# A change to a kernel

A Trainium2 kernel in raw Bass. Each change is traced through the code before it is run; then its result is given, and at the end why.

## The inputs

From the reference program:

~~~python
D_MODEL = 2048
BATCH = 1
SEQ = 256
DEPTH = 1
DEC_BATCH = 8
DEC_SEQ = 4
PAST_LEN = 256
PAGE_SIZE = 128
RW_HEADS = 16
RW_HEAD = 64
RW_WIDTH = RW_HEADS * RW_HEAD
D_DECAY_LORA = 96
D_AAA_LORA = 96
D_GATE_LORA = 128
RW_COLS = 3 * RW_WIDTH + D_DECAY_LORA + D_AAA_LORA + D_GATE_LORA
GN_EPS = 64e-5
ATT_HEADS = 8
KV_HEADS = 2
HEAD_DIM = 128
ATT_WIDTH = ATT_HEADS * HEAD_DIM
KV_WIDTH = KV_HEADS * HEAD_DIM
IDX_HEADS = 16
IDX_DIM = 64
IDX_W_SCALE = (IDX_HEADS * IDX_DIM) ** -0.5
TOPK_MAX = 256
Q_BLOCK = 128
ROPE_THETA = 10000.0
ATT_COLS = ATT_WIDTH + 2 * KV_WIDTH + IDX_HEADS * IDX_DIM + IDX_DIM + IDX_HEADS
GATE_COLS = 2 * D_MODEL
IN_COLS = RW_COLS + ATT_COLS + GATE_COLS
D_FF = 5632
CONV_W = 3
RMS_EPS = 1e-6
kernel_name = "rwkv7_dsa_gated_hybrid_step"
~~~

The reference program's inputs, by name, type and shape:

~~~text
x_prompt: float32 [1, 256, 2048]
x_sample: float32 [8, 4, 2048]
cache_k: float32 [1, 20, 128, 2, 128]
cache_v: float32 [1, 20, 128, 2, 128]
cache_kidx: float32 [1, 20, 128, 64]
state_wkv: float32 [1, 8, 16, 64, 64]
state_shift: float32 [1, 8, 3392]
state_conv: float32 [1, 8, 2, 5632]
page_table: int32 [8, 2]
norm1: float32 [1, 2048]
w_in: float32 [1, 2048, 10128]
rw_mu: float32 [1, 3392]
rw_w0: float32 [1, 1024]
rw_w2: float32 [1, 96, 1024]
rw_a0: float32 [1, 1024]
rw_a2: float32 [1, 96, 1024]
rw_g2: float32 [1, 128, 1024]
rw_k_k: float32 [1, 1024]
rw_k_a: float32 [1, 1024]
rw_r_k: float32 [1, 1024]
rw_lnx_w: float32 [1, 1024]
rw_lnx_b: float32 [1, 1024]
p_rw: float32 [1, 1024, 2048]
p_att: float32 [1, 1024, 2048]
w_o: float32 [1, 2048, 2048]
norm2: float32 [1, 2048]
w_up: float32 [1, 2048, 11264]
conv_w: float32 [1, 3, 5632]
conv_b: float32 [1, 5632]
w_down: float32 [1, 5632, 2048]
norm_f: float32 [2048]
~~~

## The kernel

This version passes the check below. Parts that the changes do not touch are left out, as marked.

~~~python
from contextlib import ExitStack
import numpy as np
import concourse.bass as bass
from concourse import mybir
F32 = mybir.dt.float32
F32R = mybir.dt.float32r
I32 = mybir.dt.int32
ALU = mybir.AluOpType
ACT = mybir.ActivationFunctionType
AX = mybir.AxisListType
P = 128
D_MODEL = 2048
SEQ = 256
DB, DS = 8, 4
NS = DB * DS
N = SEQ + NS
PAST = 256
PAGE = 128
HEADS_RW, HD = 16, 64
RW_WIDTH = HEADS_RW * HD
# ... lines 21 to 23 left out
AH, KVH, HDIM = 8, 2, 128
# ... lines 25 to 32 left out
KT = D_MODEL // P
FT = D_FF // P
RW_T = 27
ATT_T = 21
PAIRS = RW_WIDTH // P
E = 1 + SEQ + DB * (1 + DS)
TE = E - 1
T_LW, T_LA, T_LG = 24, 25, 26
T_Q, T_K, T_V, T_QI, T_KI = 27, 35, 37, 39, 47
FIRST_COLS = 24
# ... lines 43 to 45 left out
KEYS_S = PAST + DS
N_POOL = 20
BIGNEG = -1e30
MARK = -3e38
DK = 11
DU = FT // DK
# ... lines 52 to 54 left out
U_GATE = U_IN + RW_T + ATT_T
U_P = U_GATE + 2 * KT
U_O = U_P + KT
U_UP = U_O + KT
U_DOWN = U_UP + 2 * FT
def constants():
# ... lines 61 to 124 left out
    ks = np.arange(KEYS_S)
    a["causal_s"] = np.where(ks[None, :] <= PAST + (i % DS)[:, None], 0.0, BIGNEG)
# ... lines 127 to 129 left out
        ata[kx] = (o, v.shape[1])
        o += v.shape[1]
    return main, at, att, ata
MAIN_C, MAIN_AT, ATT_C, ATT_AT = constants()
ROPE_TILES = [T_KI] + [T_QI + i for i in range(8)] + [T_K, T_K + 1] + [T_Q + i for i in range(8)]
ATT_STEPS = [("sample", 0), (0, 0), (0, 1), (1, 0), (1, 1), ("sample", 1)]
# ... lines 136 to 142 stand in the diff
        self.eng, self.sem, self.n, self.base = eng, sem, 0, 0
    def mark(self, ins):
        ins.then_inc(self.sem, 1)
        self.n += 1
    def sync(self):
        self.eng.wait_ge(self.sem, self.base + self.n)
# ... lines 149 to 151 left out
    def repeat(self, count, per, body, first=0):
        start = self.base + self.n
        with self.eng.Fori(first, count) as i:
            self.base, self.n = i * per + (start - first * per), 0
            body(i)
            assert self.n == per, (self.n, per)
        self.base, self.n = start + (count - first) * per, 0
def rows_of(x):
    return x.rearrange("o p f -> (o p) f")
def step(x):
    return x.rearrange("p o f -> p (o f)")
# ... lines 163 to 168 left out
def build(nc, a, o):
# ... lines 170 to 173 left out
    def region(offset):
        def take(name, shape, dt=F32):
            t = nc.alloc_sbuf_tensor_at(name, shape, dt, offset=take.at)
            take.at += size_of(shape)
            assert take.at <= end, (name, take.at - end)
            return t
        take.at = offset
        return take
    m = region(start)
    MC = m("main_consts", [P, MAIN_C.shape[1]])
    PRM_ALL = m("pair_params_all", [P, PAIRS, NPRM])
    LMU = m("lora_mu", [P, 3])
    NORMS = m("norm_gains", [P, 3, KT])
    CONVP = m("conv_params", [P, FT, 4])
    PTAB = m("page_table", [1, 2 * DB], I32)
    WRAW = m("w_raw", [P, 2, KT, P])
    WHI = m("w_hi", [P, 2, KT, P], F32R)
    WLO = m("w_lo", [P, 2, KT, P], F32R)
    xn_at = m.at
    XN = m("x_split", [P, 2, KT, N], F32R)
    big = m.at
    m = region(big)
    XRAW = m("x_raw", [P, KT, N])
    SQ = m("squares", [P, 2, N])
    RSTD = m("rstd", [P, N])
    m = region(big)
    COLS = m("cols", [P, RW_T + ATT_T, E])
# ... lines 201 to 204 left out
    KC = m("k_cache", [P, 4, KVH, PAST])
    VC = m("v_cache", [P, 4, 2, KVH * HDIM])
# ... lines 207 to 210 left out
    QIS = m("qi_sample", [P, DB, 8, DS])
# ... lines 212 to 219 left out
    RELU = m("relu", [P, 2, 2 * SEQ + 16])
# ... lines 221 to 223 left out
    VTOK = m("v_tok", [P, 2, KVH * HDIM])
    m = region(big + (4 * (RW_T + 8) * E + 31) // 32 * 32)
    GATES = m("gates", [P, 2 * KT, N])
    r0 = m.at
    m = region(r0)
# ... lines 229 to 236 left out
    m = region(r0)
    PEXP = m("decay_exp", [P, 3, N])
    m = region(r0)
# ... lines 240 to 245 left out
    m = region(r0)
# ... lines 247 to 250 left out
    m = region(r_end)
# ... lines 252 to 268 left out
    TS = m("t_inv_s", [NS, 2, NS])
    L2S = m("l2_s", [NS, 2, NS])
    SPR = m("state_prod", [P, 2, NS])
    RS = m("rhs_s", [NS, P])
    US = m("u_s", [NS, P])
    PRM = m("pair_params", [P, NPRM])
# ... lines 275 to 280 stand in the diff
    HSQ = m("h_squares", [P, 2, N])
    HRSTD = m("h_rstd", [P, N])
    m = region(big)
    XF = m("act_split", [P, 2, FT, N], F32R)
    CPREV = m("conv_prev", [P, FT, 2 * DB])
    COUT = m("conv_out", [P, FT, 2 + 2 * DB])
    GX = m("gate_ext", [P, 2, GE])
    CV = m("conv", [P, 2, 2, CE])
    m = region(xn_at)
    H2 = m("h2", [P, KT, N])
    YO = m("y_out", [P, KT, N])
    m = region(big + size_of([P, 2 * FT, N]))
    FSQ = m("f_squares", [P, 2, N])
    FRSTD = m("f_rstd", [P, N])
    def cst(name, rows=P):
        off, w = MAIN_AT[name]
        return MC[0:rows, off:off + w]
# ... lines 298 to 300 left out
    ident, mean_ones, head_ones = cst("ident"), cst("mean_ones"), cst("head_ones")
# ... lines 302 to 308 left out
    with ExitStack() as ctx:
        BK = [ctx.enter_context(nc.psum_tensor(f"bank{i}", [P, 512], F32)) for i in range(8)]
        sems = {}
        def sem(name):
            if name not in sems:
                sems[name] = ctx.enter_context(nc.semaphore(name))
            return sems[name]
        block = ctx.enter_context(nc.Block())
        mm, tr = nc.tensor.matmul, nc.tensor.transpose
        actv = nc.scalar.activation
        V = nc.vector
        FORI_UP, FORI_P = FT // 2, KT // 4
        colsv = COLS[:].rearrange("p (g j) e -> p g j e", j=4)
        rwv = COLS[:, 0:24, :].rearrange("p (j h) e -> p j h e", j=3)
# ... lines 323 to 330 stand in the diff
                    sp.wait_ge(sem("w_split"), n - 1)
                dst = WRAW[:, slot, 0:kt, :].rearrange("p k c -> p (k c)")
                sp.dma_start(dst, src).then_inc(sem(f"w_in{slot}"), 16)
            def section(name, u0, count, per, kt=KT):
                src = a[name].rearrange("(g j) p f -> g j p f", j=per)
                def body(g):
                    for j in range(per):
                        one = src[g, j] if isinstance(g, int) else rows_of(src[bass.ds(g, 1), j])
                        load(g * per + (u0 + j), j % 2, one, kt)
                if u0 == 0:
                    body(0)
                with sp.Fori(1 if u0 == 0 else 0, count // per) as g:
# ... lines 343 to 345 left out
            section("w_p", U_P, KT, 4)
            section("w_o", U_O, KT, 4)
            section("w_up", U_UP, 2 * FT, 4)
            section("w_down", U_DOWN, KT * DU, 8, DK)
            sp.wait_ge(sem("att_out"), 16 * 4)
            sp.wait_ge(sem("sout_done"), 16 * PAIRS)
            sp.wait_ge(sem("stout_done"), 32 * PAIRS)
            sp.wait_ge(sem("out_done"), 16 * 5)
        def settle(eng):
            eng.wait_ge(sem("x_split"), 4)
# ... lines 356 to 359 left out
        def n_ge2(n):
            return not isinstance(n, int) or n >= 2
        def split_lo(eng, n, slot, kt=KT):
            eng.wait_ge(sem("w_hi"), n + 1)
            eng.tensor_tensor(WLO[:, slot, 0:kt], WRAW[:, slot, 0:kt], WHI[:, slot, 0:kt].bitcast(F32),
                             ALU.subtract).then_inc(sem("w_split"), 1)
        def split_hi(act, n, slot, kt=KT):
            act.wait_ge(sem(f"w_in{slot}"), unit_landed(n, slot))
            if n_ge2(n):
                act.wait_ge(sem("unit_done"), n - 1)
            actv(WHI[:, slot, 0:kt], WRAW[:, slot, 0:kt], ACT.Copy).then_inc(sem("w_hi"), 1)
        def unit_landed(n, slot):
# ... lines 372 to 402 stand in the diff
            made = [0]
            def fill(count):
                while count and made[0] < FIRST_COLS * KT:
                    j, k = divmod(made[0], KT)
                    todo = min(count, KT - k)
                    n = FIRST_COLS + j
                    if k == 0:
                        pe.wait_ge(sem("w_split"), n + 1)
                        pe.wait_ge(sem("unit_out"), n - 1)
                    ins = blocks(n, j % 2, range(k, k + todo), BK[j % 2][:, 0:N], XN, k == 0, k + todo == KT)
                    if k + todo == KT:
                        ins.then_inc(sem("unit_done"), 1)
                    made[0] += todo
                    count -= todo
            pe.wait_ge(sem("att_c_in"), 16)
            pe.wait_ge(sem("unit_out"), FIRST_COLS)
            pe.wait_ge(sem("slots"), 1)
            for i, t in enumerate(ROPE_TILES):
# ... lines 421 to 423 left out
                mm(BK[2 + i % 2][:, 0:TE], rot, COLS[:, t, 1:E], start=True, stop=True).then_inc(sem("rot"), 1)
                fill(FILL_ROPE)
            for qt in range(2):
                ins = tr(BK[4][:, qt * P:(qt + 1) * P], COLS[:, T_LW, 1 + qt * P:1 + (qt + 1) * P], ident)
            ins.then_inc(sem("wi_t"), 1)
            mm(BK[5][:, 0:NS], acst("sel_head"), samples(COLS[:, T_LW, 1 + SEQ:E], 5), start=True,
# ... lines 430 to 432 left out
            for c in range(4):
# ... lines 434 to 438 left out
                for b2 in range(2):
                    b = 2 * c + b2
                    for par in range(2):
                        r = slice(64 * par, 64 * par + 64)
# ... lines 443 to 445 left out
                        ins = mm(out[:, PAST:KEYS_S], q, COLS[r, T_KI, SEQ + DS * b:SEQ + DS * b + DS],
# ... lines 447 to 451 left out
            fill(FILL_TOPK_S)
            for n in range(4, 20):
                qt, i = divmod(n - 4, 8)
# ... lines 455 to 468 left out
            def sample_scores(half):
                pe.wait_ge(sem("bias_ready"), 1)
                pe.wait_ge(sem("q_grouped"), half + 1)
                pe.wait_ge(sem("kv_in"), 16 * 32 * (half + 1))
                mm(BK[7][:, 0:KEYS_S], acst("sel_query", NS)[:, half * P:(half + 1) * P], BIASS[:], start=True, stop=False,
                   skip_group_check=True)
                for b in range(4):
                    out = BK[7][32 * b:32 * b + 32]
                    for g in range(KVH):
# ... lines 478 to 480 left out
                        ins = mm(out[:, PAST:KEYS_S], q, COLS[:, T_K + g, c0:c0 + DS], start=False, stop=g == 1,
                                 skip_group_check=True)
# ... lines 483 to 555 left out
            def pair(it):
                pos = [0]
                def fill(count):
                    while count:
# ... lines 560 to 562 left out
                        if k == 0:
                            pe.wait_ge(sem("w_split"), n + 1)
                            pe.wait_ge(sem("unit_out"), n - 1)
                        ins = blocks(n, j % 2, range(k, k + todo), BK[j % 2][:, 0:N], XN, k == 0, k + todo == KT)
                        if k + todo == KT:
                            ins.then_inc(sem("unit_done"), 1)
# ... lines 569 to 572 left out
                pe.wait_ge(sem("pair_done"), v)
# ... lines 574 to 581 left out
                mm(BK[6][:, 0:N], LORA[:, 2, :], COLS[:, T_LG, 0:N], start=True, stop=True).then_inc(sem("g_mm"), 1)
# ... lines 583 to 673 left out
                def rhs_mm(c):
# ... lines 675 to 683 left out
                    for e, h in enumerate(halves):
                        mm(BK[7][h, c * CH:(c + 1) * CH], TOK[:, tt, 2 * P + e * 64:2 * P + e * 64 + 64],
                           MK[:, tt, e, P + 64 * (c % 2):P + 64 * (c % 2) + 64], start=False, stop=False,
                           skip_group_check=True)
# ... lines 688 to 695 left out
                def state_mm(c):
# ... lines 697 to 700 left out
                    for e, h in enumerate(halves):
                        ins = mm(BK[7][h, c * CH:(c + 1) * CH], UU[r, e * 64:e * 64 + 64],
                                 MB[r, tt, e, P + 64 * (c % 2):P + 64 * (c % 2) + 64], start=False, stop=True,
                                 skip_group_check=True)
# ... lines 705 to 717 left out
                mm(BK[2][0:NS, 0:P], SPR[:, 0, :], ident, start=True, stop=False, skip_group_check=True)
                for e in range(2):
                    ins = mm(BK[2][0:NS, e * 64:e * 64 + 64], MKS[:, e, 0:NS], TOKS[:, 2 * P + e * 64:2 * P + e * 64 + 64],
                             start=False, stop=True, skip_group_check=True)
# ... lines 722 to 737 left out
                for e, h in enumerate(halves):
# ... lines 739 to 744 left out
                for e, h in enumerate(halves):
                    mm(BK[7][h, SEQ:N], US[:, e * 64:e * 64 + 64], MBS[:, e, NS:2 * NS], start=True, stop=False,
                       skip_group_check=True)
                    mm(BK[7][h, SEQ:N], TOKS[:, 2 * P + e * 64:2 * P + e * 64 + 64], MKS[:, e, NS:2 * NS], start=False,
                       stop=True, skip_group_check=True)
# ... lines 750 to 762 left out
            with pe.Fori(0, PAIRS) as it:
                pair(it)
            def p_units(g):
                for j in range(4):
                    n = g * 4 + (U_P + j)
                    pe.wait_ge(sem("w_split"), n + 1)
# ... lines 769 to 778 stand in the diff
            def o_units(g):
                for j in range(4):
                    n = g * 4 + (U_O + j)
                    pe.wait_ge(sem("w_split"), n + 1)
# ... lines 783 to 801 stand in the diff
            pe.wait_ge(sem("act_split"), FT)
            pe.wait_ge(sem("up_out"), FT)
            def down_units(g):
                for j in range(2 * DU):
                    n = g * (2 * DU) + (U_DOWN + j)
                    tile, q = divmod(j, DU)
# ... lines 808 to 820 stand in the diff
                                   (LMU, "lora_mu", "lmu_in"), (AC, "att_c", "att_c_in"),
                                   (CONVP, "conv_params", "convp_in")):
# ... lines 823 to 842 stand in the diff
            def in_units(g):
                for j in range(4):
                    n = g * 4 + j
                    act.wait_ge(sem("unit_done"), n + 1)
                    if isinstance(g, int):
                        tile = COLS[:, FIRST_COLS + n, :]
                    else:
                        tile = step(colsv[:, bass.ds(g + FIRST_COLS // 4, 1), j, :])
                    unit_out(tile, j)
                    split_hi(act, n + 2, j % 2)
            def unit_out(tile, j):
                actv(tile[:, 1:1 + SEQ], BK[j % 2][:, 0:SEQ], ACT.Copy)
                actv(samples(tile[:, 1 + SEQ:E], 5), by_request(BK[j % 2][:, SEQ:N]), ACT.Copy).then_inc(sem("unit_out"), 1)
            in_units(0)
            with act.Fori(1, FIRST_COLS // 4) as g:
                in_units(g)
            made = [0, 0]
            def filled(count):
                made[0] = min(made[0] + count, FIRST_COLS * KT)
                while made[1] < made[0] // KT:
                    n = FIRST_COLS + made[1]
                    act.wait_ge(sem("unit_done"), n + 1)
                    unit_out(COLS[:, made[1], :], n % 2)
                    split_hi(act, n + 2, n % 2)
                    made[1] += 1
            filled(FILL_ROPE * len(ROPE_TILES))
            act.wait_ge(sem("roped"), len(ROPE_TILES))
            for g in range(KVH):
                actv(RT[:, g, 0:SEQ], COLS[:, T_V + g, 1:1 + SEQ], ACT.Copy)
                ins = actv(by_request(RT[:, g, SEQ:N]), samples(COLS[:, T_V + g, 1 + SEQ:E], 5), ACT.Copy)
# ... lines 873 to 875 left out
            act.dma_start(o["k"], COLS[:, T_K:T_K + KVH, 0:N]).then_inc(sem("att_out"), 16)
            act.dma_start(o["ki"], COLS[0:ID, T_KI, 0:N]).then_inc(sem("att_out"), 16)
# ... lines 878 to 882 left out
            filled(FILL_TOPK_S)
            for n in range(4, 20):
# ... lines 885 to 892 left out
                filled(FILL_DOTS)
            filled(FILL_TOPK)
            act.wait_ge(sem("v_t"), 1)
            act.wait_ge(sem("bias_ready"), 1)
            actv(VTOK[:].rearrange("p k f -> p (k f)"), BK[4][:], ACT.Copy).then_inc(sem("v_tok"), 1)
# ... lines 898 to 904 left out
            for n, (kind, which) in enumerate(ATT_STEPS):
# ... lines 906 to 920 left out
                if kind == "sample":
                    actv(PRT[:, 0:2 * P], BK[4][:, 0:2 * P], ACT.Copy)
                    actv(PRT[0:DS, 2 * P:3 * P], BK[4][0:DS, 2 * P:3 * P], ACT.Copy).then_inc(sem("p_sb"), 1)
                else:
                    actv(PRT[:, 0:512], BK[4][:], ACT.Copy).then_inc(sem("p_sb"), 1)
# ... lines 926 to 933 left out
                else:
                    actv(COLS[:, T_Q + 4 * which:T_Q + 4 * which + 4, kind * P:(kind + 1) * P],
                         BK[6][:].rearrange("p (r q) -> p r q", r=4), ACT.Copy).then_inc(sem("o_sb"), 1)
# ... lines 937 to 940 left out
            actv(COLS[0:LORA_W, T_LW, 0:N], RKV[0:LORA_W, 0, :], ACT.Tanh)
            actv(COLS[0:LORA_A, T_LA, 0:N], RKV[0:LORA_A, 1, :], ACT.Copy)
            actv(COLS[:, T_LG, 0:N], RKV[:, 2, :], ACT.Tanh, scale=0.5).then_inc(sem("lora_act"), 1)
            act.wait_ge(sem("att_out"), 4 * 16)
            def pair(it):
                v = it + 1
                halves = [slice(0, 64), slice(64, 128)]
                def stream(j):
                    n = it * 4 + (U_GATE + j)
                    act.wait_ge(sem("unit_done"), n + 1)
                    actv(step(gatesv[:, bass.ds(it, 1), j, :]), BK[j % 2][:, 0:N], ACT.Tanh,
                         scale=0.5).then_inc(sem("unit_out"), 1)
                    split_hi(act, n + 2, j % 2)
                act.wait_ge(sem("rkv"), v)
                actv(SQK[:], RKV[:, 1, :], ACT.Square, scale=PRM[:, PR_KK:PR_KK + 1]).then_inc(sem("kk_sq"), 1)
# ... lines 956 to 961 left out
                actv(step(rwv[:, 2, bass.ds(it, 1), 0:N]), BK[6][:, 0:N], ACT.Copy).then_inc(sem("g_sb"), 1)
# ... lines 963 to 969 left out
                actv(TOK[:, 0, :], BK[2][:, 0:3 * P], ACT.Copy)
                actv(TOK[:, 1, :], BK[3][:, 0:3 * P], ACT.Copy)
                actv(TOKS[:], BK[7][0:NS, 0:3 * P], ACT.Copy).then_inc(sem("tok_sb"), 1)
                stream(0)
                def evac(dst, bank, k):
                    act.wait_ge(sem("inv_mm"), v * 8 - 8 + k)
                    actv(dst[:].rearrange("p u f -> p (u f)"), BK[bank][:], ACT.Copy).then_inc(sem("inv_u"), 1)
# ... lines 977 to 984 left out
                for x in range(2):
                    src = BK[3][:, 0:DB * 2 * DS].rearrange("p (b x t) -> p x b t", b=DB, x=2)[:, x]
                    ins = actv(by_request(SPR[:, x, :]), src, ACT.Copy)
                ins.then_inc(sem("s0"), 1)
                act.wait_ge(sem("y_centred"), v)
                actv(YQ[:], YS[:], ACT.Square).then_inc(sem("y_sq"), 1)
                act.wait_ge(sem("y_var_sb"), v)
                actv(YQ[:], YQ[:], ACT.Sqrt).then_inc(sem("y_std"), 1)
# ... lines 993 to 1006 stand in the diff
                for j in range(4):
                    n = g * 4 + (U_P + j)
                    if isinstance(g, int):
                        dst = XM[:, 0, j, :]
                    else:
                        dst = step(xmv[:, 0, bass.ds(g, 1), j, :])
                    act.wait_ge(sem("unit_done"), n + 1)
                    split_hi(act, n + 2, j % 2)
                    act.wait_ge(sem("merge_sum"), g * 4 + (j + 1))
                    actv(dst, MG[:, 2 * (j % 2), :], ACT.Copy, scale=0.5).then_inc(sem("merge_hi"), 1)
# ... lines 1017 to 1035 stand in the diff
            def up_units(g):
                for j in range(2):
                    n = g * 4 + (U_UP + 2 * j)
                    act.wait_ge(sem("unit_done"), n + 1)
                    if not (isinstance(g, int)):
                        act.wait_ge(sem("conv_used"), g * 2 + (j - 1))
                    actv(GX[:, j, 2:2 + SEQ], BK[0][:, 0:SEQ], ACT.Copy)
                    actv(samples(GX[:, j, 2 + SEQ:GE], 6), by_request(BK[0][:, SEQ:N]), ACT.Copy).then_inc(sem("gate_out"), 1)
                    split_hi(act, n + 2, 0)
                    act.wait_ge(sem("conv_done"), g * 2 + (j + 1))
                    actv(CV[:, j, 1, :], CV[:, j, 0, :], ACT.Silu).then_inc(sem("silu"), 1)
                    split_hi(act, n + 3, 1)
                    act.wait_ge(sem("up_out"), g * 2 + (j + 1))
                    dst = XF[:, 0, j, :] if isinstance(g, int) else step(xfv[:, 0, bass.ds(g, 1), j, :])
                    actv(dst, CV[:, j, 0, 0:N], ACT.Copy).then_inc(sem("glu_hi"), 1)
            up_units(0)
            with act.Fori(1, FORI_UP) as g:
                up_units(g)
            act.wait_ge(sem("conv_done"), FT)
            act.dma_start(o["conv"], COUT[:]).then_inc(sem("out_done"), 16)
# ... lines 1056 to 1105 stand in the diff
            pool.dma_start(SIN[:], a["state_s"][0]).then_inc(sem("sin_in"), 16)
            def pair(it, last):
                v = it + 1
                n = it * 4 + U_GATE
                split_lo(pool, n + 2, 0)
                if not last:
                    pool.wait_ge(sem("g_mm"), v)
                    pool.dma_start(LORA[:], rows3(a["lora"][bass.ds(it + 1, 1)])).then_inc(sem("lora_in"), 16)
                split_lo(pool, n + 3, 1)
                split_lo(pool, n + 4, 0)
                pool.wait_ge(sem("state_s_done"), v)
                dst = a_or(o["wkv_s"], it)
                pool.dma_start(dst, SIN[:]).then_inc(sem("sout_done"), 16)
                pool.wait_ge(sem("state"), v * 5)
                for e, h in enumerate((slice(0, 64), slice(64, 128))):
                    pool.dma_start(a_or(o["wkv_p"], it)[h, :], STT[h, h]).then_inc(sem("stout_done"), 16)
                split_lo(pool, n + 5, 1)
                pool.wait_ge(sem("sout_done"), v * 16)
                if not last:
                    pool.dma_start(SIN[:], rows3(a["state_s"][bass.ds(it + 1, 1)])).then_inc(sem("sin_in"), 16)
                pool.wait_ge(sem("stout_done"), v * 32)
                if not last:
                    pool.tensor_tensor(STT[:], ident, ident, ALU.subtract).then_inc(sem("state"), 1)
            def rows3(x):
                return x.rearrange("o p a b -> (o p) a b")
            def a_or(x, it):
                if isinstance(it, int):
                    return x[it]
                x = x[bass.ds(it, 1)]
                return rows3(x) if len(x.shape) == 4 else rows_of(x)
            with pool.Fori(0, PAIRS - 1) as it:
                pair(it, False)
            pair(PAIRS - 1, True)
        @block.vector
        def _(dve):
            st = Steps(dve, sem("dve_step"))
            dve.wait_ge(sem("norms_in"), 16)
            def norm(k, rstd, src, dst, gain, split):
                dve.wait_ge(sem("norm_sq_used"), KT * (k + 1))
# ... lines 1145 to 1162 stand in the diff
            V.memset(COLS[:, RW_T:, 1 + SEQ:E:5], 0.0)
# ... lines 1164 to 1169 stand in the diff
            in_units(0)
            with dve.Fori(1, FIRST_COLS // 4) as g:
                in_units(g)
            dve.wait_ge(sem("att_c_in"), 16)
            for i, t in enumerate(ROPE_TILES):
                kind = "head" if t < T_V else "idx"
                dve.wait_ge(sem("rot"), i + 1)
                V.tensor_tensor(RT[:, 0, :], BK[2 + i % 2][:, 0:TE], acst("sin_" + kind), ALU.mult).then_inc(sem("rot_used"), 1)
                st.done(V.tensor_tensor(RT[:, 1, :], COLS[:, t, 1:E], acst("cos_" + kind), ALU.mult))
                dve.wait_ge(sem("rot_used"), i + 1)
                st.mark(V.tensor_tensor(COLS[:, t, 0:SEQ], RT[:, 0, 0:SEQ], RT[:, 1, 0:SEQ], ALU.add))
                if T_QI <= t < T_KI:
                    dst = QIS[:, :, t - T_QI, :]
                else:
                    dst = by_request(COLS[:, t, SEQ:N])
                V.tensor_tensor(dst, samples(RT[:, 0, SEQ:TE], 5), samples(RT[:, 1, SEQ:TE], 5),
# ... lines 1186 to 1209 left out
            for n in range(4, 20):
                qt, i = divmod(n - 4, 8)
                dve.wait_ge(sem("relu"), n + 1)
                for par in range(2):
                    src = RELU[:, n % 2, par * SEQ:(par + 1) * SEQ]
                    w = WI[:, qt, 2 * i + par:2 * i + par + 1]
                    base = ACC[:, qt, :] if i or par else acst("causal")[:, qt * SEQ:(qt + 1) * SEQ]
                    ins = V.scalar_tensor_tensor(ACC[:, qt, :], src, w, base, ALU.mult, ALU.add)
# ... lines 1218 to 1265 left out
            V.tensor_copy(SHO[:, :, 1:1 + DB], COLS[:, 0:RW_T, SEQ + 5:E:5]).then_inc(sem("shift_out"), 1)
# ... lines 1267 to 1278 left out
            mix(COLS[:, T_LW:T_LG + 1, :], RKV, LMU).then_inc(sem("lora_mix"), 1)
# ... lines 1280 to 1282 left out
            V.tensor_scalar(PRM_ALL[:, :, PR_A0H], PRM_ALL[:, :, PR_A0H], 0.5, None, ALU.mult).then_inc(sem("pair_done"), 1)
            dve.wait_ge(sem("pair_done"), 1)
            def pair(it):
# ... lines 1286 to 1291 left out
                src = rwv[:, :, bass.ds(it, 1), :].rearrange("p j o e -> p (j o) e")
                mix(src, RKV, PRM).then_inc(sem("rkv"), 1)
# ... lines 1294 to 1321 left out
                V.tensor_tensor(step(rwv[:, 1, bass.ds(it, 1), 0:N]), BK[4][:, 0:N], v_, ALU.mult).then_inc(sem("bonus"), 1)
# ... lines 1323 to 1401 left out
                for e in range(2):
                    for dst, val in ((UM, US[:, e * HD:(e + 1) * HD]), (VM, TOKS[:, 2 * P + e * HD:2 * P + (e + 1) * HD])):
                        ins = V.tensor_tensor(dst[:, e, :].rearrange("p (b f) -> p b f", b=DB), spread(val, 1, [NS, DB, HD]),
# ... lines 1405 to 1422 left out
                V.scalar_tensor_tensor(YS[:], BK[3][:, 0:N], -1.0 / HD, YS[:], ALU.mult, ALU.add).then_inc(sem("y_centred"), 1)
# ... lines 1424 to 1427 left out
                st.done(V.tensor_tensor(YS[:], YS[:], YQ[:], ALU.mult))
                st.done(V.tensor_scalar(YS[:], YS[:], prm(PR_LW), prm(PR_LB), ALU.mult, ALU.add))
                st.done(V.tensor_tensor(YS[:], YS[:], step(rwv[:, 1, bass.ds(it, 1), 0:N]), ALU.add))
                dve.wait_ge(sem("g_sb"), v)
                V.tensor_tensor(step(rwv[:, 0, bass.ds(it, 1), 0:N]), YS[:], step(rwv[:, 2, bass.ds(it, 1), 0:N]),
# ... lines 1433 to 1446 stand in the diff
                    m1 = g * 4 + (j + 1)
                    b, s0 = 2 * (j % 2), 2 * (j % 2)
                    if isinstance(g, int):
                        ga, gb, hi, lo = GATES[:, j, :], GATES[:, KT + j, :], XM[:, 0, j, :], XM[:, 1, j, :]
                    else:
                        ga, gb = step(gatesv[:, bass.ds(g, 1), j, :]), step(gatesv[:, bass.ds(g + KT // 4, 1), j, :])
                        hi, lo = (step(xmv[:, x, bass.ds(g, 1), j, :]) for x in range(2))
                    dve.wait_ge(sem("unit_done"), n + 1)
                    if not (isinstance(g, int) and j < 2):
# ... lines 1456 to 1460 left out
                    split_lo(dve, n + 2, j % 2)
                    dve.wait_ge(sem("merge_hi"), m1)
                    V.scalar_tensor_tensor(lo, MG[:, s0, :], 0.5, hi.bitcast(F32), ALU.mult, ALU.subtract).then_inc(sem("merged"), 1)
            p_units(0)
            with dve.Fori(1, FORI_P) as g:
                p_units(g)
            def o_units(g):
                for j in range(4):
                    n = g * 4 + (U_O + j)
                    t = H[:, j, :] if isinstance(g, int) else step(hv[:, bass.ds(g, 1), j, :])
# ... lines 1471 to 1481 stand in the diff
            dve.wait_ge(sem("convp_in"), 16)
            xfv = XF[:].rearrange("p x (g j) n -> p x g j n", j=2)
            cpv = CPREV[:].rearrange("p (g j) n -> p g j n", j=2)
            cov = COUT[:].rearrange("p (g j) n -> p g j n", j=2)
            cfv = CONVP[:].rearrange("p (g j) n -> p g j n", j=2)
            def up_pair(g, j):
                n = g * 4 + (U_UP + 2 * j)
                p1 = g * 2 + (j + 1)
                if isinstance(g, int):
                    prev, out, cf, hi, lo = CPREV[:, j, :], COUT[:, j, :], CONVP[:, j, :], XF[:, 0, j, :], XF[:, 1, j, :]
                else:
                    prev, out, cf = (step(x[:, bass.ds(g, 1), j, :]) for x in (cpv, cov, cfv))
                    hi, lo = (step(xfv[:, x, bass.ds(g, 1), j, :]) for x in range(2))
# ... lines 1495 to 1504 left out
                split_lo(dve, n + 2, 0)
                dve.wait_ge(sem("silu"), p1)
                dve.wait_ge(sem("unit_done"), n + 2)
# ... lines 1508 to 1511 left out
                split_lo(dve, n + 3, 1)
                dve.wait_ge(sem("glu_hi"), p1)
                V.tensor_tensor(lo, c[:, 0:N], hi.bitcast(F32), ALU.subtract).then_inc(sem("act_split"), 1)
# ... lines 1515 to 1517 left out
            st.repeat(FORI_UP, UP_STEPS, lambda g: (up_pair(g, 0), up_pair(g, 1)), first=1)
            dve.wait_ge(sem("h_back"), 16)
            h2v = H2[:].rearrange("p (g j) n -> p g j n", j=2)
            def down_units(g, count=2 * DU):
                for j in range(2 * DU):
                    n = g * (2 * DU) + (U_DOWN + j)
                    tile, q = divmod(j, DU)
                    if q == DU - 1:
                        dve.wait_ge(sem("unit_done"), n + 1)
                        t = H2[:, 2 * g + tile, :] if isinstance(g, int) else step(h2v[:, bass.ds(g, 1), tile, :])
                        V.tensor_tensor(t, t, BK[tile][:, 0:N], ALU.add).then_inc(sem("down_out"), 1)
                    if j < count:
                        split_lo(dve, n + 2, j % 2, DK)
            with dve.Fori(0, KT // 2 - 1) as g:
                down_units(g)
            down_units(KT // 2 - 1, 2 * DU - 2)
            norm(2, FRSTD, H2, YO, 2, False)
def units(w, tiles=None):
# ... lines 1536 to 1617 left out
~~~

## The check

Each version is built for the chip and then run in the instruction-level simulator with its race detector on. The run must end, and the outputs must be finite and agree with the reference within bounds. A version can fail by a data race, a semaphore race, a deadlock, NaN or inf, wrong values, a read of memory that it has not written, or a refusal by the build. The simulator fills memory that was never written with NaN and refuses most reads of bytes that still belong to an earlier tile.

## Change 1, to the kernel above

~~~diff
--- before.py
+++ after.py
@@ -136,7 +136,7 @@
 PAIR_STEPS = 20
 UP_STEPS = 6
 POOL_LOADS_FROM = 13
-FILL_ROPE, FILL_TOPK_S, FILL_DOTS, FILL_TOPK, FILL_SCORES, FILL_SOFTMAX, FILL_P_T = 4, 24, 2, 64, 8, 8, 10
+FILL_ROPE, FILL_TOPK_S, FILL_DOTS, FILL_TOPK, FILL_SCORES, FILL_SOFTMAX, FILL_P_T = 4,24,2,64,8,8,10
 (PR_MUR, PR_MUK, PR_MUV, PR_A0H, PR_KK, PR_KA, PR_RK, PR_LW, PR_LB, NPRM) = range(10)
 class Steps:
     def __init__(self, eng, sem):
@@ -275,6 +275,8 @@
     PC = m("chunk_decay", [P, NCH + DB])
     m = region(big)
     XM = m("merged_split", [P, 2, KT, N], F32R)
+    m = region(big)
+    HN = m("h_normed", [P, KT, N])
     m = region(r0)
     H = m("h", [P, KT, N])
     MG = m("merge_tmp", [P, 4, N])
@@ -323,8 +325,10 @@
         gatesv = GATES[:].rearrange("p (g j) n -> p g j n", j=4)
         @block.sync
         def _(sp):
-            sp.dma_start(XRAW[:], a["x"]).then_inc(sem("x_in"), 16)
-            sp.dma_start(MC[:], a["main_c"]).then_inc(sem("main_c_in"), 16)
+            for i in range(4):
+                sp.dma_start(XRAW[:, 4 * i:4 * i + 4, :], a["x"][:, 4 * i:4 * i + 4, :]).then_inc(sem(f"x_in{i}"), 16)
+                if i == 0:
+                    sp.dma_start(MC[:], a["main_c"]).then_inc(sem("main_c_in"), 16)
             sp.dma_start(NORMS[:], a["norms"]).then_inc(sem("norms_in"), 16)
             def load(n, slot, src, kt=KT):
                 if not isinstance(n, int) or n >= 2:
@@ -372,31 +376,30 @@
             return (n - slot) * 8 + 16
         @block.tensor
         def _(pe):
-            def norm_sum(k, squares):
-                for t in range(KT):
-                    pe.wait_ge(sem("norm_sq"), KT * k + t + 1)
-                    mm(BK[2][:, 0:N], mean_ones, squares[:, t % 2, :], start=t == 0,
-                       stop=t == KT - 1).then_inc(sem("norm_sq_used"), 1)
-            def blocks(n, slot, ks, out, rhs, first=True, last=True, kt=KT):
+            def norm_sum(k, t, slot, squares):
+                pe.wait_ge(sem("norm_sq"), t + (KT * k + 1))
+                mm(BK[2][:, 0:N], mean_ones, squares[:, slot, :], start=isinstance(t, int) and t == 0, stop=True,
+                   skip_group_check=True).then_inc(sem("norm_sq_used"), 1)
+            def blocks(n, slot, ks, out, rhs, first=True, last=True, k_from=0, split_from=None):
                 for k in ks:
-                    hi, lo, w, wl = rhs[:, 0, k0(k, rhs)], rhs[:, 1, k0(k, rhs)], WHI[:, slot, k], WLO[:, slot, k]
+                    if split_from is not None and k % 4 == 0:
+                        pe.wait_ge(sem("x_split"), split_from + k // 4 + 1)
+                    hi, lo, w, wl = rhs[:, 0, k_from + k], rhs[:, 1, k_from + k], WHI[:, slot, k], WLO[:, slot, k]
                     mm(out, wl, hi, start=first and k == ks[0], stop=False, skip_group_check=True)
                     mm(out, w, lo, start=False, stop=False, skip_group_check=True)
                     ins = mm(out, w, hi, start=False, stop=last and k == ks[-1], skip_group_check=True)
                 return ins
-            koff = [0]
-            def k0(k, rhs):
-                return k + koff[0]
             pe.wait_ge(sem("main_c_in"), 16)
-            norm_sum(0, SQ)
-            pe.wait_ge(sem("x_split"), 4)
+            for t in range(KT):
+                norm_sum(0, t, t % 2, SQ)
             def in_units(g):
                 for j in range(4):
                     n = g * 4 + j
                     pe.wait_ge(sem("w_split"), n + 1)
                     if n_ge2(n):
                         pe.wait_ge(sem("unit_out"), n - 1)
-                    blocks(n, j % 2, range(KT), BK[j % 2][:, 0:N], XN).then_inc(sem("unit_done"), 1)
+                    blocks(n, j % 2, range(KT), BK[j % 2][:, 0:N], XN,
+                           split_from=0 if isinstance(g, int) and j == 0 else None).then_inc(sem("unit_done"), 1)
             in_units(0)
             with pe.Fori(1, FIRST_COLS // 4) as g:
                 in_units(g)
@@ -769,10 +772,14 @@
                     if not (isinstance(g, int) and j < 2):
                         pe.wait_ge(sem("p_out"), g * 4 + (j - 1))
                     b = 2 * (j % 2)
-                    blocks(n, j % 2, range(0, 8), BK[b][:, 0:N], XN)
-                    blocks(n, j % 2, range(8, 16), BK[b + 1][:, 0:N], XN).then_inc(sem("unit_done"), 1)
+                    if isinstance(g, int) and j == 0:
+                        pe.wait_ge(sem("o_split"), 1)
+                    blocks(n, j % 2, range(8, 16), BK[b + 1][:, 0:N], XN)
+                    if isinstance(g, int) and j == 0:
+                        pe.wait_ge(sem("o_split"), 2)
+                    blocks(n, j % 2, range(0, 8), BK[b][:, 0:N], XN).then_inc(sem("unit_done"), 1)
             pe.wait_ge(sem("unit_out"), U_P)
-            pe.wait_ge(sem("o_split"), 4)
+            pe.wait_ge(sem("y_centred"), PAIRS)
             p_units(0)
             with pe.Fori(1, FORI_P) as g:
                 p_units(g)
@@ -783,19 +790,21 @@
                     if not (isinstance(g, int) and j < 2):
                         pe.wait_ge(sem("h_sum"), g * 4 + (j - 1))
                     blocks(n, j % 2, range(KT), BK[j % 2][:, 0:N], XM).then_inc(sem("unit_done"), 1)
+                    if not (isinstance(g, int) and j == 0):
+                        norm_sum(1, g * 4 + (j - 1), (j - 1) % 2, HSQ)
             pe.wait_ge(sem("merged"), KT)
             o_units(0)
             with pe.Fori(1, FORI_P) as g:
                 o_units(g)
-            norm_sum(1, HSQ)
-            pe.wait_ge(sem("x_split"), 8)
+            norm_sum(1, KT - 1, (KT - 1) % 2, HSQ)
             def up_units(g):
                 for j in range(4):
                     n = g * 4 + (U_UP + j)
                     pe.wait_ge(sem("w_split"), n + 1)
                     if not (isinstance(g, int) and j < 2):
                         pe.wait_ge(sem("up_out" if j % 2 else "gate_out"), g * 2 + (j // 2))
-                    blocks(n, j % 2, range(KT), BK[j % 2][:, 0:N], XN).then_inc(sem("unit_done"), 1)
+                    blocks(n, j % 2, range(KT), BK[j % 2][:, 0:N], XN,
+                           split_from=4 if isinstance(g, int) and j == 0 else None).then_inc(sem("unit_done"), 1)
             up_units(0)
             with pe.Fori(1, FORI_UP) as g:
                 up_units(g)
@@ -808,13 +817,14 @@
                     pe.wait_ge(sem("w_split"), n + 1)
                     if q == 0 and not isinstance(g, int):
                         pe.wait_ge(sem("down_out"), g * 2 + (tile - 1))
-                    koff[0] = q * DK
-                    blocks(n, j % 2, range(DK), BK[tile][:, 0:N], XF, q == 0, q == DU - 1).then_inc(sem("unit_done"), 1)
-                koff[0] = 0
+                    blocks(n, j % 2, range(DK), BK[tile][:, 0:N], XF, q == 0, q == DU - 1,
+                           k_from=q * DK).then_inc(sem("unit_done"), 1)
+                    if q == 1 and not (isinstance(g, int) and tile == 0):
+                        norm_sum(2, g * 2 + (tile - 1), (tile - 1) % 2, FSQ)
             down_units(0)
             with pe.Fori(1, KT // 2) as g:
                 down_units(g)
-            norm_sum(2, FSQ)
+            norm_sum(2, KT - 1, (KT - 1) % 2, FSQ)
         @block.scalar
         def _(act):
             for dst, src, name in ((SHP, "shift_prev", "shp_in"), (PRM_ALL, "pair_params", "prm_in"),
@@ -823,20 +833,24 @@
                 if dst is not SHP and dst is not AC:
                     act.dma_start(dst[:], a[src]).then_inc(sem(name), 16)
             for t in range(KT):
-                act.wait_ge(sem("x_in"), 16)
+                if t % 4 == 0:
+                    act.wait_ge(sem(f"x_in{t // 4}"), 16)
                 if t >= 2:
                     act.wait_ge(sem("norm_sq_used"), t - 1)
                 actv(SQ[:, t % 2, :], XRAW[:, t, :], ACT.Square).then_inc(sem("norm_sq"), 1)
-            def norm_tail(k, rstd, tiles, split):
+            def norm_root(k, rstd):
                 act.wait_ge(sem("norm_ms"), k + 1)
                 actv(rstd[:], rstd[:], ACT.Sqrt).then_inc(sem("norm_rms"), 1)
-                if split:
-                    for i in range(4):
-                        act.wait_ge(sem("normed"), 4 * k + i + 1)
-                        actv(XN[:, 0, 4 * i:4 * i + 4, :], tiles[:, 4 * i:4 * i + 4, :], ACT.Copy).then_inc(sem("x_hi"), 1)
+            def norm_hi(k, tiles, i):
+                act.wait_ge(sem("normed"), 4 * k + i + 1)
+                actv(XN[:, 0, 4 * i:4 * i + 4, :], tiles[:, 4 * i:4 * i + 4, :], ACT.Copy).then_inc(sem("x_hi"), 1)
+            norm_root(0, RSTD)
             split_hi(act, 0, 0)
+            norm_hi(0, XRAW, 0)
+            norm_hi(0, XRAW, 1)
             split_hi(act, 1, 1)
-            norm_tail(0, RSTD, XRAW, True)
+            norm_hi(0, XRAW, 2)
+            norm_hi(0, XRAW, 3)
             act.wait_ge(sem("x_split"), 4)
             act.dma_start(SHP[:], a["shift_prev"]).then_inc(sem("shp_in"), 16)
             act.dma_start(AC[:], a["att_c"]).then_inc(sem("att_c_in"), 16)
@@ -993,14 +1007,14 @@
                 stream(3)
             with act.Fori(0, PAIRS) as it:
                 pair(it)
+            act.wait_ge(sem("unit_done"), U_P)
+            actv(XN[:, 0, 8:16, :], COLS[:, T_Q:T_Q + 8, 0:N], ACT.Copy).then_inc(sem("o_hi"), 1)
             act.wait_ge(sem("pair_done"), 1 + PAIRS)
+            actv(XN[:, 0, 0:8, :], COLS[:, 0:8, 0:N], ACT.Copy).then_inc(sem("o_hi"), 1)
             act.wait_ge(sem("sout_done"), 16 * PAIRS)
             act.wait_ge(sem("stout_done"), 32 * PAIRS)
             act.dma_start(H[:], a["x"]).then_inc(sem("h_in"), 16)
-            act.wait_ge(sem("pair_done"), 1 + PAIRS)
-            actv(XN[:, 0, 0:8, :], COLS[:, 0:8, 0:N], ACT.Copy).then_inc(sem("o_hi"), 1)
-            actv(XN[:, 0, 8:16, :], COLS[:, T_Q:T_Q + 8, 0:N], ACT.Copy).then_inc(sem("o_hi"), 1)
-            act.wait_ge(sem("o_split"), 4)
+            act.wait_ge(sem("o_split"), 2)
             xmv = XM[:].rearrange("p x (g j) n -> p x g j n", j=4)
             hv = H[:].rearrange("p (g j) n -> p g j n", j=4)
             def p_units(g):
@@ -1017,19 +1031,23 @@
             p_units(0)
             with act.Fori(1, FORI_P) as g:
                 p_units(g)
+            def square(k, t, src, dst):
+                if not (isinstance(t, int) and t < 2):
+                    act.wait_ge(sem("norm_sq_used"), t + (KT * k - 1))
+                actv(dst, src, ACT.Square).then_inc(sem("norm_sq"), 1)
             def o_units(g):
                 for j in range(4):
                     split_hi(act, g * 4 + (U_O + j + 2), j % 2)
+                    act.wait_ge(sem("h_sum"), g * 4 + (j + 1))
+                    square(1, g * 4 + j, H[:, j, :] if isinstance(g, int) else step(hv[:, bass.ds(g, 1), j, :]), HSQ[:, j % 2, :])
             o_units(0)
             with act.Fori(1, FORI_P) as g:
                 o_units(g)
             act.wait_ge(sem("h_sum"), KT)
             act.dma_start(h_spill, H[:].rearrange("p k n -> p (k n)")).then_inc(sem("h_spilled"), 16)
-            for t in range(KT):
-                if t >= 2:
-                    act.wait_ge(sem("norm_sq_used"), KT + t - 1)
-                actv(HSQ[:, t % 2, :], H[:, t, :], ACT.Square).then_inc(sem("norm_sq"), 1)
-            norm_tail(1, HRSTD, H, True)
+            norm_root(1, HRSTD)
+            for i in range(4):
+                norm_hi(1, HN, i)
             act.wait_ge(sem("x_split"), 8)
             act.dma_start(CPREV[:], a["conv_prev"]).then_inc(sem("cprev_in"), 16)
             xfv = XF[:].rearrange("p x (g j) n -> p x g j n", j=2)
@@ -1056,50 +1074,55 @@
             act.wait_ge(sem("h_spilled"), 16)
             act.wait_ge(sem("unit_done"), U_DOWN)
             act.dma_start(H2[:].rearrange("p k n -> p (k n)"), h_spill).then_inc(sem("h_back"), 16)
+            h2v = H2[:].rearrange("p (g j) n -> p g j n", j=2)
             def down_units(g, count=2 * DU):
-                for j in range(count):
-                    split_hi(act, g * (2 * DU) + (U_DOWN + j + 2), j % 2, DK)
-            with act.Fori(0, KT // 2 - 1) as g:
+                for j in range(2 * DU):
+                    tile, q = divmod(j, DU)
+                    if j < count:
+                        split_hi(act, g * (2 * DU) + (U_DOWN + j + 2), j % 2, DK)
+                    if q == DU - 1:
+                        act.wait_ge(sem("down_out"), g * 2 + (tile + 1))
+                        t = H2[:, 2 * g + tile, :] if isinstance(g, int) else step(h2v[:, bass.ds(g, 1), tile, :])
+                        square(2, g * 2 + tile, t, FSQ[:, tile, :])
+            down_units(0)
+            with act.Fori(1, KT // 2 - 1) as g:
                 down_units(g)
             down_units(KT // 2 - 1, 2 * DU - 2)
-            act.wait_ge(sem("down_out"), KT)
-            for t in range(KT):
-                if t >= 2:
-                    act.wait_ge(sem("norm_sq_used"), 2 * KT + t - 1)
-                actv(FSQ[:, t % 2, :], H2[:, t, :], ACT.Square).then_inc(sem("norm_sq"), 1)
-            norm_tail(2, FRSTD, None, False)
+            norm_root(2, FRSTD)
             for i in range(4):
                 act.wait_ge(sem("normed"), 8 + i + 1)
                 act.dma_start(o["y"][:, 4 * i:4 * i + 4, :], YO[:, 4 * i:4 * i + 4, :]).then_inc(sem("out_done"), 16)
         @block.gpsimd
         def _(pool):
             pool.dma_start(PTAB[:], a["page_table"]).then_inc(sem("ptab_in"), 16)
+            split_lo(pool, 0, 0)
+            split_lo(pool, 1, 1)
             pool.wait_ge(sem("ptab_in"), 16)
             pool.wait_ge(sem("x_split"), 4)
-            def load_kv(b):
-                for j in range(2):
-                    i = 2 * b + j
-                    page = pool.value_load(PTAB[0:1, i:i + 1], min_val=0, max_val=N_POOL - 1)
-                    keys = slice(j * PAGE, (j + 1) * PAGE)
-                    for g in range(KVH):
-                        pool.dma_start(KC[:, b % 4, g, keys], rows_of(a["cache_k"][bass.ds(page, 1), g])).then_inc(sem("kv_in"), 16)
-                        pool.dma_start(VC[:, b % 4, j, g * P:(g + 1) * P],
-                                       rows_of(a["cache_v"][bass.ds(page, 1), g])).then_inc(sem("kv_in"), 16)
+            def load_kv(b, j):
+                i = 2 * b + j
+                page = pool.value_load(PTAB[0:1, i:i + 1], min_val=0, max_val=N_POOL - 1)
+                keys = slice(j * PAGE, (j + 1) * PAGE)
+                for g in range(KVH):
+                    pool.dma_start(KC[:, b % 4, g, keys], rows_of(a["cache_k"][bass.ds(page, 1), g])).then_inc(sem("kv_in"), 16)
+                    pool.dma_start(VC[:, b % 4, j, g * P:(g + 1) * P],
+                                   rows_of(a["cache_v"][bass.ds(page, 1), g])).then_inc(sem("kv_in"), 16)
             for b in range(DB):
                 for j in range(2):
                     page = pool.value_load(PTAB[0:1, 2 * b + j:2 * b + j + 1], min_val=0, max_val=N_POOL - 1)
                     for par in range(2):
                         pool.dma_start(KIC[64 * par:64 * par + 64, b, j * PAGE:(j + 1) * PAGE],
                                        rows_of(a["cache_kidx"][bass.ds(page, 1)])).then_inc(sem("ki_in"), 16)
-            for b in range(4):
-                load_kv(b)
+            for i in range(8):
+                load_kv(i // 2, i % 2)
+            pool.wait_ge(sem("w_split"), FIRST_COLS + 2)
             for n in range(FIRST_COLS + 2, U_GATE + 2):
                 split_lo(pool, n, n % 2)
                 late = n - FIRST_COLS - POOL_LOADS_FROM
-                if late >= 0 and late < 4:
+                if late >= 0 and late < 8:
                     if late == 0:
                         pool.wait_ge(sem("pv"), 1)
-                    load_kv(4 + late)
+                    load_kv(4 + late // 2, late % 2)
             pool.wait_ge(sem("pair_done"), 1)
             pool.memset(STT[:], 0.0).then_inc(sem("state"), 1)
             pool.dma_start(LORA[:], a["lora"][0]).then_inc(sem("lora_in"), 16)
@@ -1145,18 +1168,17 @@
                 V.tensor_scalar(rstd[:], BK[2][:, 0:N], RMS_EPS, None, ALU.add).then_inc(sem("norm_ms"), 1)
                 dve.wait_ge(sem("norm_rms"), k + 1)
                 st.done(V.reciprocal(rstd[:], rstd[:]))
-                for t in range(KT):
-                    ins = V.scalar_tensor_tensor(dst[:, t, :], src[:, t, :], NORMS[:, k, t:t + 1], rstd[:], ALU.mult, ALU.mult)
-                    if t % 4 == 3:
+                for i in range(5):
+                    if i < 4:
+                        for t in range(4 * i, 4 * i + 4):
+                            ins = V.scalar_tensor_tensor(dst[:, t, :], src[:, t, :], NORMS[:, k, t:t + 1], rstd[:],
+                                                         ALU.mult, ALU.mult)
                         ins.then_inc(sem("normed"), 1)
-                if split:
-                    for i in range(4):
-                        q = slice(4 * i, 4 * i + 4)
-                        dve.wait_ge(sem("x_hi"), 4 * k + i + 1)
+                    if split and i:
+                        q = slice(4 * i - 4, 4 * i)
+                        dve.wait_ge(sem("x_hi"), 4 * k + i)
                         V.tensor_tensor(XN[:, 1, q, :], dst[:, q, :], XN[:, 0, q, :].bitcast(F32),
                                         ALU.subtract).then_inc(sem("x_split"), 1)
-            split_lo(dve, 0, 0)
-            split_lo(dve, 1, 1)
             norm(0, RSTD, XRAW, XRAW, 0, True)
             dve.wait_ge(sem("x_split"), 4)
             V.memset(COLS[:, :, 0:1], 0.0)
@@ -1164,6 +1186,7 @@
             dve.wait_ge(sem("shp_in"), 16)
             V.tensor_copy(COLS[:, 0:RW_T, 1 + SEQ:E:5], SHP[:]).then_inc(sem("slots"), 1)
             V.memset(QZ[:].rearrange("p g b h t -> p (g b h t)"), 0.0)
+            dve.wait_ge(sem("w_split"), 2)
             def in_units(g):
                 for j in range(4):
                     split_lo(dve, g * 4 + (j + 2), j % 2)
@@ -1433,14 +1456,13 @@
                                 ALU.mult).then_inc(sem("pair_done"), 1)
             st.repeat(PAIRS, PAIR_STEPS, pair)
             dve.wait_ge(sem("pair_done"), 1 + PAIRS)
-            for i, t in ((0, 0), (1, T_Q)):
+            for i, (x, t) in enumerate(((8, T_Q), (0, 0))):
                 dve.wait_ge(sem("o_hi"), i + 1)
-                V.tensor_tensor(XN[:, 1, 8 * i:8 * i + 8, :], COLS[:, t:t + 8, 0:N], XN[:, 0, 8 * i:8 * i + 8, :].bitcast(F32),
-                                ALU.subtract).then_inc(sem("o_split"), 2)
+                V.tensor_tensor(XN[:, 1, x:x + 8, :], COLS[:, t:t + 8, 0:N], XN[:, 0, x:x + 8, :].bitcast(F32),
+                                ALU.subtract).then_inc(sem("o_split"), 1)
             dve.wait_ge(sem("w_split"), U_P + 2)
             xmv = XM[:].rearrange("p x (g j) n -> p x g j n", j=4)
             hv = H[:].rearrange("p (g j) n -> p g j n", j=4)
-            dve.wait_ge(sem("h_in"), 16)
             def p_units(g):
                 for j in range(4):
                     n = g * 4 + (U_P + j)
@@ -1471,11 +1493,12 @@
                     dve.wait_ge(sem("unit_done"), n + 1)
                     V.tensor_tensor(t, t, BK[j % 2][:, 0:N], ALU.add).then_inc(sem("h_sum"), 1)
                     split_lo(dve, n + 2, j % 2)
+            dve.wait_ge(sem("h_in"), 16)
             o_units(0)
             with dve.Fori(1, FORI_P) as g:
                 o_units(g)
+            norm(1, HRSTD, H, HN, 1, True)
             dve.wait_ge(sem("h_spilled"), 16)
-            norm(1, HRSTD, H, H, 1, True)
             dve.wait_ge(sem("x_split"), 8)
             V.memset(GX[:, :, 0:2], 0.0)
             dve.wait_ge(sem("cprev_in"), 16)
~~~

### Trace

1. Hunks in order.
 - FILL line: spacing only.
 - `HN` is new at `big`, over `XM`.
 - The `XRAW` load becomes four DMAs on `x_in0..3`.
 - `norm_sum` handles one tile per call in BK[2]; `blocks` gains `k_from` and `split_from`; the bulk `x_split` waits go.
 - `p_units`: halves swapped, with waits on `o_split` 1 and 2 and on `y_centred`.
 - `o_units` and `down_units`: `norm_sum` interleaved.
 - ScalarE: `norm_root`, `norm_hi`, `square`; `o_hi` comes earlier and in the other order; the H load follows it.
 - Pool: units 0 and 1 of `split_lo`; `load_kv(b, j)`; a wait on `w_split` 26.
 - VectorE: norm loop staggered; `o_split` +1 twice; the `h_in` wait moves to before `o_units`; norm 1 writes `HN`, with the `h_spilled` wait after it.

2. Input load. Tile t waits `x_in{t // 4}`, so t=0, 4, 8, 12 take the four waits and each semaphore belongs to one DMA. VectorE writes XRAW in place only after `norm_sq_used` 16, which follows all 16 squares and so all four loads. Ordered.

3. Does staggered norm 0 cycle? VectorE i=0 posts normed 1. At i=1 it posts normed 2, then waits `x_hi` 1. ScalarE runs `norm_root(0)`, `split_hi` 0, then `norm_hi` 0, which needs normed 1. At i=4 VectorE only waits `x_hi` 4. ScalarE's `split_hi` 1 needs only the weight DMA, since `n_ge2(1)` is false. PE unit 0 takes `x_split` 1..4 at k=0, 4, 8, 12, and later units follow it on PE. No cycle.

4. `w_split` incrementers. Pool posts 1 and 2; VectorE has `dve.wait_ge(sem("w_split"), 2)` before unit 2, and its units 2..25 bring the count to 26. Pool waits 26 before unit 26. Its last pair ends with unit `28 + U_GATE + 5 = U_P + 1`, giving U_P+2, which VectorE waits for. Every handover is closed. Pool's subtract has SBUF operands only, so its lack of a PSUM port does not matter.

5. PE accumulation in BK[2], k=1. At g=0, j=1, t=0 is an int, so start is True; j=2 gives t=1. In the loop at g=1, j=0, t = 3 and slot (-1)%2 = 1, matching HSQ[:, 3%2]. The closing call is t=15, slot 1. The Trainium skill's PSUM page says `last_mm` acts as 0x0 and, of these matmul flags, only `first_mm` clears bits, over one bank; so stop=True on each call is harmless, and the starts in BK[0] and BK[1] leave BK[2] alone. BK[2]'s previous use is p unit j=3; `merged` KT precedes `o_units`, after VectorE's use of those banks.

6. Interlocks in `o_units`. Unit j=1 completes, then `norm_sum` t=0 waits norm_sq 17. ScalarE's square 0 needs h_sum 1, which needs unit 0. Square 2 waits `norm_sq_used` 17, posted after unit 1, and unit 2 precedes `norm_sum` 1. ScalarE issues `split_hi` U_O+j+2 before its h_sum wait, so `split_lo` is fed. No cycle; the last value is norm_sq 32.

7. `down_units`, DU=4. At g=0, j=3, ScalarE squares t=0 after down_out 1; PE uses it at j=5 (tile 1, q=1), with start True. At g=1, j=1, t = 1 and slot 1. Square t=2 waits norm_sq_used 33, already posted at g=0, j=5. At g=7 count is 6, yet the loop reaches j=7 for t=15. PE closes with t=15, slot 1. `k_from=q * DK` replaces koff: q=3, k=10 gives 43. Counts agree.

8. FSQ starts where XF ends, at big+101376, and takes 2304 bytes. CPREV holds 44*16*4 = 2816 from the same place, so FSQ lies wholly within CPREV and misses COUT. CPREV's convolution work is over at conv_done 44, which ScalarE waits for before any square. Closed.

9. `HN` takes 18432 bytes at big, over XM. VectorE writes it after norm_sq_used 32, posted after every o unit on PE. ScalarE's later XF hi writes follow x_split 8, after all HN readers. H is no longer overwritten by norm 1, so the spill may run beside it. XF's low half does reach H (r0 is big+78464), but VectorE waits h_spilled before the up section. CPREV's load over MG, HSQ and HRSTD follows x_split 8, after their last use. Ordered.

10. `o_hi`. ScalarE writes XN[:,0,8:16] after unit_done U_P, so the gate units have finished reading XN. The second half waits pair_done. VectorE posts o_split 1 for x=8 and 2 for x=0. PE unit U_P uses 8..15 after o_split 1 and 0..7 after 2, into BK[b+1] and BK[b] as before. VectorE reaches this loop only after all pairs, so its pair reads of banks 2 and 3 are over.

11. Late KV loads. Eight calls of four DMAs give 32, matching `16 * 32 * (half + 1)`. The last comes after unit 44 (13+24+7), formerly after unit 40. That needs `split_hi` 44, hence 43 units done: 19 filled units, or 304 of the fill blocks. Before the steps the total is 76+24+32+64 = 196; at 26 a step, five steps give 326. If the last sample's scores follow five whole steps, 304 is met. The exact places of those fills are left out, so a cycle is neither shown nor wholly excluded.

12. The moved `h_in` wait. Formerly VectorE waited it before p_units, which implied `sout_done` and `stout_done`, because ScalarE waits those before issuing H's load. Now the first MG write, for p unit 0, follows only unit_done, o_split and w_split U_P+2. Pool posts that w_split before its final `sout_done` wait. So MG at r0+18432..23040 has no printed order against the last pair's DMA reads of SIN and STT. Whether MG shares bytes with SIN or STT depends on allocations in lines 229 to 268, which are left out. If they overlap, this is a race; the printed lines do not establish that.

13. Later MG writes and all XM writes: XM's low half waits merge_hi, posted by ScalarE after its sout and stout waits. H is first read by VectorE after `h_in`. Only the two earliest MG units are exposed.

14. Weighing. Every printed count and slot closes. The riskiest new access closed by a line is the HN write over XM, closed by `dve.wait_ge(sem("norm_sq_used"), KT * (k + 1))`. Two doubts remain on unseen lines: the first MG writes against the state DMAs, which would be a data race, and, less likely, the late KV loads, which would hang. Neither is shown, so the forecast is a pass with the race as the main alternative.

Verdict before the run: it passes the check (chance of passing: 64 in 100).

### Result

The version passed the check.

## Why change 1 passed

A near version failed with a semaphore race:

~~~text
SemaphoreRace: DVE (I-6671) increments semaphore 108:w_split from 2 to 3 and is not ordered after SP (I-157)'s wait for it >= 2, which can be met by Pool (I-5921) (incremented it to 2) and also by this update: on hardware the wait may pass after either.
~~~

From that version to this one:

~~~diff
--- before.py
+++ after.py
@@ -1116,4 +1116,5 @@
             for i in range(8):
                 load_kv(i // 2, i % 2)
+            pool.wait_ge(sem("w_split"), FIRST_COLS + 2)
             for n in range(FIRST_COLS + 2, U_GATE + 2):
                 split_lo(pool, n, n % 2)
@@ -1186,4 +1187,5 @@
             V.tensor_copy(COLS[:, 0:RW_T, 1 + SEQ:E:5], SHP[:]).then_inc(sem("slots"), 1)
             V.memset(QZ[:].rearrange("p g b h t -> p (g b h t)"), 0.0)
+            dve.wait_ge(sem("w_split"), 2)
             def in_units(g):
                 for j in range(4):
~~~

The place most easily broken is the split of weight units 0 and 1, which this change moves from VectorE to Pool as `split_lo(pool, 0, 0)` and `split_lo(pool, 1, 1)`. Before, VectorE posted every early `w_split` increment itself, so one in-order queue kept the count in unit order. Now Pool posts 1 and 2 and VectorE continues from unit 2.

VectorE's unit 2 split waits `w_hi` 3. The `split_hi` behind it waits `unit_done` 1, which means only unit 0 has finished. Nothing in that chain covers Pool's split of unit 1.

`dve.wait_ge(sem("w_split"), 2)` supplies the missing order. The near version lacks it. The message says SP's wait for >= 2 can be met by Pool's increment to 2 and also by DVE's update from 2 to 3. That wait is likely load 3's, from `sp.wait_ge(sem("w_split"), n - 1)`. If VectorE's increment came second, load 3 could refill `WRAW` slot 1 while Pool still reads unit 1 from it, and PE could start unit 1 without its `WLO` (not run).

The deciding rule comes from the message: a wait must not be satisfiable by either of two unordered increments. With the added line VectorE cannot increment until Pool's two have landed.

On a chip. No chip run of this version is shown, and a pass in the simulator leaves that open.

The trace in hindsight. Step 4 decided it: it named both incrementers and closed the handover with `dve.wait_ge(sem("w_split"), 2)`, without deriving what breaks otherwise. Step 14 ranked the `HN` write as riskier.

Step 13 is false: "Only the two earliest MG units are exposed". At j=0 VectorE waits `merge_hi` 1 before reaching j=1, and ScalarE posts that after its `sout_done` and `stout_done` waits, so only one unit, the first, is exposed.

Steps 11 and 12 rested on left-out lines: fill placement and allocations. The pass settles both for the simulator: no hang over the late loads, and no reported race between MG and the state DMAs. It does not show whether absent overlap or an unseen wait closes the latter.

To carry over. When work that posts to a counting semaphore moves to another engine, check that the next engine's first increment is ordered after the earlier engine's last, or after each wait that it could otherwise meet, since a count alone does not say which unit finished.
